# A change to a kernel

A Trainium2 kernel in raw Bass. Each change is traced through the code before it is run; then its result is given, and at the end why.

## The inputs

From the reference program:

~~~python
D_MODEL = 1024
BATCH = 1
SEQ = 512
DEPTH = 1
CHUNK = 64
Q_BLOCK = 128
CONV_DIM = D_MODEL // 2
CONV_WIDTH = 3
N_HEADS = 8
NOPE_DIM = 64
ROPE_DIM = 32
V_DIM = 64
Q_LORA = 384
KV_LORA = 256
ROPE_THETA = 10000.0
D_FF = 2816
PLE_DIM = 256
EPS = 1e-6
QK_DIM = NOPE_DIM + ROPE_DIM
SPLIT_SIZES = (CONV_DIM, CONV_DIM, CONV_DIM, Q_LORA, KV_LORA, ROPE_DIM, D_MODEL, D_MODEL)
N_IN = CONV_DIM * 3 + Q_LORA + KV_LORA + ROPE_DIM + 2 * D_MODEL
DEPTH_2 = 2
N_A_LAYERS = DEPTH_2 // 2
N_B_LAYERS = DEPTH_2 - N_A_LAYERS
MEM_LEN = 256
MEM_HEADS = 4
MEM_HEAD_DIM = 64
MEM_W = MEM_HEADS * MEM_HEAD_DIM
MIX_W = D_MODEL
MAIN_W = MIX_W - MEM_W
GLA_HEADS = 4
GLA_DV = MAIN_W // GLA_HEADS
GLA_DK = GLA_DV // 2
GLA_RANK = 16
GLA_GATE_NORM = 16.0
GLA_CHUNK = 16
NSA_HEADS = 12
NSA_GROUPS = 4
NSA_HEAD_DIM = MAIN_W // NSA_HEADS
NSA_REP = NSA_HEADS // NSA_GROUPS
CMP_BLOCK = 32
CMP_STRIDE = 16
CMP_HIDDEN = 128
SEL_BLOCK = 64
SEL_TOPK = 16
WINDOW = 512
Q_BLOCK_2 = 64
def setup_inputs(seed=0):
    out = dict(first_inputs(seed))
    for name, value in second_inputs(seed + 1).items():
        if name != "x":
            out[name + "_2"] = value
    return out
def setup_inputs(seed=0):
    import zlib
    import numpy as np
    out = dict(_drawn_inputs(seed))
    spreads = {}
    factors = {'g_q_lat': 8.0,
     'g_kv_lat': 7.558,
     'b_ffn_conv': 7.341,
     'mem_2': 2.972,
     'norm_mix_2': 8.0,
     'norm_mem_2': 8.0,
     'w_mem_kv_2': 2.954,
     'norm_ffn_2': 8.0,
     'conv_b_2': 8.0,
     'gla_w_gate_up_2': 4.158,
     'gla_b_gate_2': 37.217,
     'gla_out_norm_2': 8.0,
     'kv_norm_2': 24.841,
     'cmp_pos_2': 32.265,
     'cmp_b1_2': 176.815,
     'cmp_b2_2': 200.0,
     'rel_bias_2': 12.988,
     'final_norm_2': 22.89}
    for name, (base, spread) in spreads.items():
        noise = np.random.default_rng([zlib.crc32(name.encode()), seed]).standard_normal(out[name].shape)
        drawn = base * np.exp(spread * noise) if base else spread * noise
        out[name] = jnp.asarray(drawn.astype(out[name].dtype))
    for name, factor in factors.items():
        out[name] = (out[name] * factor).astype(out[name].dtype)
    return out
~~~

## The kernel

This version passes the check below. Parts that the changes do not touch are left out, as marked.

~~~python
from contextlib import ExitStack
import numpy as np
import concourse.bass as bass
from concourse import mybir
P = 128
S = 512
TT = S // P
D = 1024
KD = D // P
EPS = 1e-6
NEG = -1e30
CONV = 512
# ... lines 13 to 17 left out
F_DIM = 2816
KF_ = F_DIM // P
PLE = 256
MEM = 256
MH, MDH = 4, 64
GH, GDK, GDV, GR = 4, 96, 192, 16
NH, NG, NDH = 12, 4, 64
REP = NH // NG
CMP_B, CMP_S, CMP_H = 32, 16, 128
# ... lines 27 to 32 left out
LEVELS = 7
# ... lines 34 to 46 left out
    units, at = [], UNIT
# ... lines 48 to 54 left out
def _cols(w, first, n=P):
# ... lines 56 to 66 left out
    def tiles(w, firsts, n=P):
# ... lines 68 to 82 left out
    at = 3 * CONV
# ... lines 84 to 109 left out
    for first in range(2 * nk, 2 * nk + 2 * nv, 256):
# ... lines 111 to 131 left out
    at, where = 0, {}
# ... lines 133 to 144 left out
def columns(a):
    out = np.zeros((P, N_COL), np.float32)
    def put(name, v, step=1, shift=0):
        m = np.asarray(v, np.float32).reshape(-1, P).T
        at = COL[name] + shift
# ... lines 150 to 159 left out
    for name, w, b in (("ffn0", a["conv_ffn_w"][0], a["b_ffn_conv"][0]),
                       ("ffn1", a["conv_w_2"][0], a["conv_b_2"][0]),
                       ("ffn2", a["conv_w_2"][1], a["conv_b_2"][1])):
        for half in range(2):
            part = slice(half * F_DIM, (half + 1) * F_DIM)
# ... lines 165 to 172 left out
        at = COL[f"pos{i}"]
        out[:, at:at + LP] = a["cmp_pos_2"][i].reshape(LP, P).T
        at = COL[f"w2_{i}"]
# ... lines 176 to 180 left out
    half = ROPE // 2
# ... lines 182 to 216 left out
def decay_tables():
    t, i = np.arange(P)[:, None], np.arange(P)[None, :]
    sums, masks = [(t > i) | (i == P - 1)], [np.eye(P)]
    for lv in range(1, LEVELS + 1):
        b = 2 ** lv
        mid = i // b * b + b // 2 - 1
        late = i > mid
        sums.append(np.where(late, (t > mid) & (t <= i), (t > i) & (t <= mid)))
        if lv < LEVELS:
            masks.append((t // b == i // b) & (t % b < b // 2) & (i % b >= b // 2))
    sums.append(t <= i)
# ... lines 228 to 237 stand in the diff
           + 8 + 4 + 4 + 4 + 9 + 8 + U_FFN_UP + U_FFN_DOWN)
U_LATENT = 34 + 3 + 2 + 4
U_MEMORY = U_LATENT + 4 + 8 + 4 + U_FFN_UP + U_FFN_DOWN + 2 + 8 + 4 + 11 + 12
U_BRANCH = U_MEMORY + 8 + U_FFN_UP + U_FFN_DOWN + 8 + 4 + 9 + 4
class Count:
    def __init__(self, eng):
        self.eng, self.n, self.loop = eng, {}, None
    def did(self, ins, sem, wait=True):
        ins.then_inc(sem, 1)
        self.n[sem] = self.n.get(sem, 0) + 1
        if wait:
            self.eng.wait_ge(sem, self.at(sem))
    def tell(self, sem):
        self.eng.sem_inc(sem, 1)
        self.n[sem] = self.n.get(sem, 0) + 1
    def at(self, sem):
        n = self.n.get(sem, 0)
        if self.loop is None:
            return n
        i, start, per = self.loop
        return i * per[sem] + n if sem in per else n
# ... lines 259 to 262 left out
        for sem, n in self.n.items():
# ... lines 264 to 267 left out
def build_program(nc, weights, x_t, p_t, mem_t, cols, rws, positions, rel, wgate, consts, chunk, buckets,
                  sums, masks, out):
    ctx = ExitStack()
    base = [17408]
    def fix(name, shape, dt=F32):
# ... lines 273 to 294 left out
    mkt, mv = zip(*[(fix(f"mkt{i}", [P, 2, MEM]), fix(f"mv{i}", [P, 2, MH * MDH])) for i in range(2)])
# ... lines 296 to 298 left out
    decay = fix("decay", [P, GH * TT])
# ... lines 300 to 302 left out
    def put(name, shape, at, dt=F32):
        assert arena + at + int(np.prod(shape[1:])) * 4 <= 229344, (name, arena, at)
        return nc.alloc_sbuf_tensor_at(name, shape, dt, offset=arena + at)
    stat = put("stat", [P, 2, 3, 8], 90 * KB + 512)
# ... lines 307 to 337 left out
    qg = put("qg", [P, GH, S], 0)
    kg = put("kg", [P, GH, S], 8 * KB)
    vg = put("vg", [P, TT, GH * GDV], 16 * KB)
    gg = put("gg", [P, TT, GH * GDV], 28 * KB)
    lahi = put("lahi", [P, TT, GH * GDK], 40 * KB, F32R)
    lalo = nc.alloc_sbuf_tensor_at("lalo", [P, TT, GH * GDK], F32R, offset=u_at + 4128)
# ... lines 344 to 347 left out
    dm = put("dm", [P, N_SUMS, P], 70 * KB, F32R)
    mk = put("mk", [P, N_MASKS, P], 74 * KB + 512)
    mq1 = put("mq1", [P, 2, S], 78 * KB)
# ... lines 351 to 357 left out
    s_m = [put("s_m0", [P, 2, TT, MEM], 28 * KB), put("s_m1", [P, 2, TT, MEM], 46 * KB)]
# ... lines 359 to 378 left out
    zhi = [put(f"zhi{j}", [P, LP, NG * NCMP], at * KB, F32R) for j, at in enumerate((62, 78))]
    zlo = [put(f"zlo{j}", [P, LP, NG * NCMP], at * KB, F32R) for j, at in enumerate((70, 54))]
# ... lines 381 to 390 stand in the diff
    ident, ones = const[:, 0:P], const[:, P:2 * P]
    def C(name, i=0, n=1, p=slice(None)):
# ... lines 393 to 406 stand in the diff
    mark = {}
    zeros = rstd_m[:, :]
# ... lines 409 to 417 left out
        for pair in range(HA // 2):
# ... lines 419 to 422 left out
        for pair in range(MH // 2):
# ... lines 424 to 432 left out
    def branch_couples():
        def half(e):
            return slice(e * NDH, (e + 1) * NDH)
        def small(pairs):
            n = len(pairs)
            items, turns = [], []
            for e in range(2):
# ... lines 440 to 443 left out
                first, last = 2 * pairs[0] + e, 2 * pairs[-1] + e + 1
# ... lines 445 to 449 left out
        for pair in range(NH // 2):
# ... lines 451 to 462 left out
    class Plan:
# ... lines 464 to 489 left out
        def turn(self, g):
# ... lines 491 to 495 left out
        at = sum(len(x["src"]) for x in c["turns"][0][:k]) * P
        return at, at + len(c["turns"][0][k]["src"]) * P
    def readers(c, k):
        before, (a0, a1) = c["latest"], place(c, k)
# ... lines 500 to 504 left out
        before, x = c["held"], c["items"][e][j]
# ... lines 506 to 521 left out
            sp.wait_ge(sem["w_split"], j - RAW + 1)
# ... lines 523 to 525 left out
                sp.wait_ge(sem["w_split"], i * RING + (j - RAW + 1))
                load(i * RING + j, j)
        for unit in range(N_UNITS // RING * RING, N_UNITS):
            sp.wait_ge(sem["w_split"], unit - RAW + 1)
            load(unit, unit % RING)
        for k in range(KD):
            sp.wait_ge(sem["out_ready"], k + 1)
            sp.dma_start(out[:, k, :], h[:, k, :]).then_inc(sem["out_done"], 16)
        sp.wait_ge(sem["out_done"], 16 * KD)
    @block.gpsimd
    def _(pool):
        def split(unit, j, turn, used):
            pool.wait_ge(loaded[j], turn)
            if used is not None:
                pool.wait_ge(sem["w_used"], used)
            pool.sem_inc(sem["w_open"], 1)
            nc.gpsimd.tensor_scalar(whi[:, j, :], wraw[:, j % RAW, :], 1.0, 1.0, ALU.mult, ALU.mult).then_inc(sem["w_hi"], 1)
            pool.wait_ge(sem["w_hi"], unit + 1)
            nc.gpsimd.tensor_tensor(wlo[:, j, :], wraw[:, j % RAW, :], plain(whi[:, j, :]),
                                    ALU.subtract).then_inc(sem["w_split"], 1)
# ... lines 546 to 556 left out
        def normalise(plan, s):
            for g in plan.steps():
# ... lines 559 to 562 left out
                for e in range(2):
# ... lines 564 to 568 left out
                    else:
                        p_ = s[:, 2 * c["slot"] + e, x["off"]:x["off"] + x["n"]]
                        r = stat[:, c["slot"], 2, 2 * j + e:2 * j + e + 1]
                        ins = nc.gpsimd.tensor_scalar(p_, p_, r, c["gate"](j, e) if c["gate"] else 1.0, ALU.mult,
                                                      ALU.mult)
                    ins.then_inc(sem["pn_ready"], 1)
# ... lines 575 to 581 stand in the diff
                                    .to_broadcast([P, GH, GDV]), ALU.mult).then_inc(sem["gn_ready"], 1)
        splits(U_MEMORY + RING - 1, U_BRANCH + RING - 1)
# ... lines 584 to 589 left out
    def _(pe):
# ... lines 591 to 598 left out
        def open_tile(tile, turn=None):
            if turn is not None:
                pe.wait_ge(sem["acc_free"], turn)
            elif tile >= 4:
                pe.wait_ge(sem["acc_free"], tile - 3)
# ... lines 604 to 606 left out
                m.then_inc(sem["w_used"], 1)
# ... lines 608 to 621 left out
                    pe.wait_ge(sem["x_ready"], arrivals[k])
# ... lines 623 to 625 left out
                        pe.wait_ge(sem["w_split"], un + 1)
# ... lines 627 to 629 left out
                          sem["acc_ready"] if turn == KD - 1 else None)
                    un += piece % 8 == 7
            t += WIDE
        def stationary(x_hi, x_lo, kts, tiles, n=S, fresh=0, late=None, between=None):
# ... lines 634 to 639 left out
                        pe.wait_ge(sem["w_split"], un + 1)
                    if m == 0 and k < fresh and (late is None or k == 0 or k > late):
                        pe.wait_ge(sem["x_ready"], xs + (k if late is None else max(k, late)) + 1)
# ... lines 643 to 647 left out
                          sem["acc_ready"] if k == kts - 1 else None)
# ... lines 649 to 663 left out
                            pe.wait_ge(sem["w_split"], i * (groups * per) + (un + unit + 1))
                        if fresh and m == 0 and k in fresh:
                            pe.wait_ge(sem["x_ready"], fresh[k])
# ... lines 667 to 669 left out
                              sem["acc_ready"] if k == kts - 1 else None)
            t += turns * groups
            un += turns * groups * per
        def moving(x_hi, x_lo, kts, n, tiles=TT):
# ... lines 674 to 679 left out
                    pe.wait_ge(sem["w_split"], un + 1)
# ... lines 681 to 685 left out
                          sem["acc_ready"] if k == kts - 1 else None)
# ... lines 687 to 689 left out
        def half_moving(half):
# ... lines 691 to 693 left out
            for k in range(KD):
                if k % 4 == 0:
                    pe.wait_ge(sem["w_split"], un + k // 4 + 1)
                slot, c = (un + k // 4) % RING, k % 4 * 256
                for i in range(2):
                    a = slice((2 * half + i) * P, (2 * half + i + 1) * P)
                    three(bank(t + i, 256), xhi[:, k, a], xlo[:, k, a], whi[:, slot, c:c + 256],
                          wlo[:, slot, c:c + 256], k == 0, k == KD - 1, half and k % 4 == 0 and i == 0,
                          sem["acc_ready"] if k == KD - 1 else None)
            un += 2 * half
            t += 2
        def sum_features(n, cols_=S):
            nonlocal bc, ss
            ss += n
            pe.wait_ge(sem["ss_added"], ss)
# ... lines 709 to 715 stand in the diff
                .then_inc(sem["bc_ready"], 1)
            bc += 1
        def sum_tokens(tiles=TT):
            nonlocal bc
            pe.wait_ge(sem["rs_ready"], bc)
# ... lines 721 to 725 left out
        def memory(layer, between):
# ... lines 727 to 730 left out
            for k in range(KD):
                pe.wait_ge(sem["x_ready"], xs + k + 1)
                if k % 2 == 0:
                    pe.wait_ge(sem["w_split"], un + 1)
# ... lines 735 to 737 left out
                first, last = k == 0, k == KD - 1
                done = sem["acc_ready"] if last else None
# ... lines 740 to 749 left out
            t += 4
            xs += KD
# ... lines 752 to 758 stand in the diff
                c, j = plan.round(g)
                if c is None:
# ... lines 761 to 763 left out
                for e in range(2):
                    item = c["item"] + 2 * j + e
                    if item - plan.first["item"] < 4:
                        pe.wait_ge(sem["acc_free"], opened - (opened - 1 - item) % 4)
# ... lines 768 to 783 left out
            def turn(g):
# ... lines 785 to 787 left out
                for e in range(2):
                    items, x = c["items"][e], c["turns"][e][k]
                    pe.wait_ge(sem["pn_ready"], c["item"] + 2 * (len(items) - 1) + e + 1)
                    last = plan.turn(g - 1)
# ... lines 792 to 798 left out
                    for b, a in enumerate(x["src"]):
                        if c["kind"] == "small":
                            o, of = sc[0:x["width"], e, b * P:(b + 1) * P], a
                        else:
                            o, of = sc[:, e, b * P:(b + 1) * P], s[:, 2 * c["slot"] + e, a:a + P]
                        m = nc.tensor.transpose(o, of, ident)
                    m.then_inc(sem["t_ready"], 1)
            def values(g):
# ... lines 807 to 810 left out
                last = k == len(c["turns"][0]) - 1
# ... lines 812 to 861 left out
                             start=True, stop=True).then_inc(sem["acc_ready"], 1)
# ... lines 863 to 877 left out
        pe.wait_ge(sem["x_ready"], xs + HA // 2)
# ... lines 879 to 889 left out
        pe.wait_ge(sem["x_ready"], xs + 2)
# ... lines 891 to 904 left out
        for i in range(TT):
            open_tile(t)
            nc.tensor.matmul(bank(t, GH * GDK), lr[0:GR, i * P:(i + 1) * P], wg[0:GR, :],
                             start=True, stop=True).then_inc(sem["acc_ready"], 1)
            t += 1
        stationary(xhi, xlo, KD, 4)
        for hd in range(GH):
            open_tile(t)
            for i in range(TT):
                w = slice(i * P, (i + 1) * P)
# ... lines 915 to 934 stand in the diff
                    pe.wait_ge(sem["mn_ready"], 2 * pair + e + 1)
                    if pair:
                        pe.wait_ge(sem["mc_ready"], 2 * b + e + 1)
# ... lines 938 to 940 left out
                    m.then_inc(sem["mt_ready"], 1)
        def memory_values(pair):
            nonlocal t
            open_tile(t)
            for b in range(2):
                for e in range(2):
                    pe.wait_ge(sem["mc_ready"], 4 * pair + 2 * b + e + 1)
# ... lines 948 to 951 left out
            m.then_inc(sem["acc_ready"], 1)
            t += 1
            mark["memory", pair] = t
        def filler():
            nonlocal halves
# ... lines 957 to 985 stand in the diff
                                                ident[0:GDK, 0:GDK])
                    elif lv == LEVELS:
                        m = nc.tensor.matmul(acc[0:P // 2, t % 4, i * P // 2:(i + 1) * P // 2],
                                             fb[:, i * P:i * P + P // 2], fb[:, i * P + P // 2:(i + 1) * P],
                                             start=True, stop=True)
                    else:
                        m = nc.tensor.matmul(acc[:, t % 4, i * P:(i + 1) * P], fb[:, i * P:(i + 1) * P],
# ... lines 993 to 999 stand in the diff
            pe.wait_ge(sem["acc_free"], mark["filled", 6])
            for tiles in ((0, 1), (2,)):
                open_tile(t)
                for i in tiles:
                    m = nc.tensor.matmul(acc[0:GDK, t % 4, i % 2 * GDV:(i % 2 + 1) * GDV],
                                         kout[:, i, hd * GDK:(hd + 1) * GDK], vg[:, i, hd * GDV:(hd + 1) * GDV],
                                         start=True, stop=True)
                m.then_inc(sem["acc_ready"], 1)
# ... lines 1008 to 1016 stand in the diff
        memory_values(0)
        memory_turns(1)
        filler()
        memory_values(1)
# ... lines 1021 to 1048 stand in the diff
                m = nc.tensor.matmul(og_bank[i][hd], at_[:, hd, w], vg[:, i, vcols], start=True, stop=i == 0)
                if i:
                    m = nc.tensor.matmul(og_bank[i][hd], qg[0:GDK, hd, w], st[i - 1][0:GDK, vcols], start=False,
                                         stop=True)
                if hd % 2:
                    m.then_inc(sem["o_ready"], 1)
        mark["og"] = t
        def og_turn(i):
            nonlocal t
            pe.wait_ge(sem["og_ready"], i + 1)
            for first, last in ((0, 4), (4, 6)):
# ... lines 1060 to 1063 left out
                m.then_inc(sem["acc_ready"], 1)
# ... lines 1065 to 1083 left out
        pe.wait_ge(sem["x_ready"], xs + 2)
# ... lines 1085 to 1096 left out
        m.then_inc(sem["acc_ready"], 1)
# ... lines 1098 to 1101 left out
                         stop=True).then_inc(sem["acc_ready"], 1)
# ... lines 1103 to 1108 left out
        m.then_inc(sem["acc_ready"], 1)
# ... lines 1110 to 1116 left out
        pe.wait_ge(sem["x_ready"], xs)
# ... lines 1118 to 1122 left out
    def _(dve):
# ... lines 1124 to 1128 left out
        V = nc.vector
        def take(p=P, cols_=S):
            i = t if n.loop is None else n.loop[0] * n.loop[2][sem["acc_free"]] + t
            dve.wait_ge(sem["acc_ready"], i + 1)
            return acc[0:p, t % 4, 0:cols_]
        def give(ins):
            nonlocal t
            n.did(ins, sem["acc_free"])
            t += 1
        def did(ins):
            n.did(ins, sem["dve_step"])
        def split(hi, lo, src, gain=None):
            if gain is None:
                did(V.tensor_copy(hi, src))
                n.did(V.tensor_tensor(lo, src, plain(hi), ALU.subtract), sem["x_ready"])
            else:
                did(V.tensor_scalar(hi, src, gain, None, ALU.mult))
                n.did(V.scalar_tensor_tensor(lo, src, gain, plain(hi), ALU.mult, ALU.subtract),
                      sem["x_ready"])
        def add_square(first, cols_=S):
# ... lines 1149 to 1154 left out
                dve.wait_ge(sem["ss_added"], sqs)
                ins = V.tensor_tensor(sqsum[:, 0:cols_], sqsum[:, 0:cols_], s, ALU.add)
            n.did(ins, sem["ss_added"], False)
# ... lines 1158 to 1160 left out
            dve.wait_ge(sem["rs_ready"], rs + 1)
            did(V.reciprocal(to, to))
            rs += 1
        def stage(gain, before=None, squares=True, late=False):
# ... lines 1165 to 1180 left out
                          sem["dve_step"], False)
# ... lines 1182 to 1188 left out
                    n.did(ins, sem["x_ready"], False)
                if k < KD:
                    dve.wait_ge(sem["dve_step"], n.at(sem["dve_step"]))
# ... lines 1192 to 1213 left out
            per = {sem["acc_free"]: 4, sem["u_ready"]: 4, sem["dve_step"]: 4, sem["c_ready"]: 4,
                   sem["fm_ready"]: 2, sem["x_ready"]: 2}
# ... lines 1216 to 1222 left out
                    n.did(V.tensor_tensor(lo, fprod, plain(hi), ALU.subtract), sem["x_ready"])
# ... lines 1224 to 1278 left out
                              sem["dve_step"], False)
                    dve.wait_ge(sem["dve_step"], n.at(sem["dve_step"]))
# ... lines 1281 to 1324 left out
                      sem["x_ready"])
# ... lines 1326 to 1366 left out
            n.did(V.tensor_tensor(ylo[:, i, :], conv[i % 2], plain(yhi[:, i, :]), ALU.subtract), sem["x_ready"])
# ... lines 1368 to 1399 left out
        dve.wait_ge(sem["rs_ready"], rs + 1)
# ... lines 1401 to 1404 left out
        for first, count, gain, root in ((0, 3, "q_lat", rstd2), (3, 2, "kv_lat", rstd3)):
# ... lines 1406 to 1418 left out
            n.did(V.tensor_tensor(qf[rot, i, :], a[rot, :], cs[rot, :], ALU.mult), sem["dve_step"], False)
# ... lines 1420 to 1425 left out
            n.did(V.tensor_scalar(kf[0:NOPE, 2 * i, :], a[0:NOPE, :], -QK ** -0.5, None, ALU.mult), sem["dve_step"], False)
# ... lines 1427 to 1440 left out
            n.tell(sem["x_ready"])
        for i in range(KD):
            a = acc[:, (t0 + i) % 4, :]
            dve.wait_ge(sem["acc_ready"], t0 + i + 1)
# ... lines 1445 to 1469 left out
            n.tell(sem["acc_free"])
# ... lines 1471 to 1503 left out
        flat = "p a b -> p (a b)"
        dve.wait_ge(sem["gl_ln"], 1)
        n.did(V.scalar_tensor_tensor(la[:, :, :].rearrange(flat), la[:, :, :].rearrange(flat), 0.0,
                                     glt[:, :, :].rearrange(flat), ALU.min, ALU.subtract), sem["la_raw"])
        for i in range(2):
            if i == 1:
                dve.wait_ge(sem["lah_ready"], 1)
                n.did(V.tensor_tensor(lalo[:, :, :].rearrange(flat), la[:, :, :].rearrange(flat),
                                      plain(lahi[:, :, :]).rearrange(flat), ALU.subtract), sem["la_ready"], False)
            give(V.scalar_tensor_tensor(mq1[:, i, :], take(), -MDH ** -0.5, rstd[:, :], ALU.mult, ALU.mult))
        halves = 0
        def take_half():
            nonlocal halves
            to = vg if halves < 6 else gg
            c = halves // 2 % 3 * 256
            for i in range(halves % 2 * 2, halves % 2 * 2 + 2):
                give(V.tensor_scalar(to[:, i, c:c + 256], take(P, 256), rstd_t[:, i:i + 1], None, ALU.mult))
            halves += 1
        def tiled(ap, n_=P):
            return ap.rearrange("p (a b) -> p a b", b=n_)
# ... lines 1524 to 1543 stand in the diff
            for e in range(2):
                for i in range(TT):
                    p_ = s_m[pair][:, e, i, :]
                    ins = V.tensor_scalar(p_, p_, stat[:, pair, 2, TT * e + i:TT * e + i + 1], None, ALU.mult)
                    n.did(ins, sem["mn_ready" if i == TT - 1 else "dve_step"], False)
# ... lines 1549 to 1586 stand in the diff
                    n.tell(sem["kout_ready"])
                elif lv == LEVELS:
                    give(V.tensor_copy(to[0:P // 2, :, P // 2:P], tiled(take(P // 2, S // 2), P // 2)))
                else:
                    mask = mk[:, lv:lv + 1, :].bitcast(I32).to_broadcast([P, TT, P])
                    give(V.copy_predicated(to, mask, tiled(take())))
        def states(hd):
            to = slice(hd * GDV, (hd + 1) * GDV)
            a = take(GDK, 2 * GDV)
            did(V.tensor_copy(st[0][0:GDK, to], a[:, 0:GDV]))
            for i in range(1, TT - 1):
                of = a[:, GDV:2 * GDV] if i == 1 else take(GDK, GDV)
                ins = V.scalar_tensor_tensor(st[i][0:GDK, to], st[i - 1][0:GDK, to],
# ... lines 1600 to 1621 stand in the diff
                  sem["x_ready"], False)
        his += 2
        def og_norm(i):
# ... lines 1625 to 1627 left out
            dve.wait_ge(sem["gn_ready"], i + 1)
            for hd in range(GH):
                vcols = slice(hd * GDV, (hd + 1) * GDV)
# ... lines 1631 to 1638 stand in the diff
                a = take(P, (last - first) * P).rearrange("p (c n) -> p c n", n=P)
                to = slice(i * P, (i + 1) * P)
# ... lines 1641 to 1644 left out
                n.tell(sem["x_ready"])
# ... lines 1646 to 1658 left out
        def windows(j):
# ... lines 1660 to 1665 left out
            flat = "p a b -> p (a b)"
# ... lines 1667 to 1701 left out
        n.tell(sem["gates_raw"])
# ... lines 1703 to 1712 left out
        n.tell(sem["kc_ready"])
        did(V.memset(vcw[:, :, :].rearrange("p a b -> p (a b)"), 0.0))
        a = take(NCMP, NG * NDH).rearrange("p (g d) -> p g d", d=NDH)
        for pair in range(NH // 2):
# ... lines 1717 to 1721 left out
                did(ins)
            else:
# ... lines 1724 to 1730 stand in the diff
            residual(k)
            if k:
# ... lines 1733 to 1741 left out
        for k in range(KD):
            n.did(V.scalar_tensor_tensor(h[:, k, :], h[:, k, :], C("final", k), rstd[:, :], ALU.mult,
                                         ALU.mult), sem["out_ready"])
    @block.scalar
    def _(act):
# ... lines 1747 to 1751 left out
        A = nc.scalar
        def load(to, what, name):
            act.dma_start(to, what).then_inc(sem[name], 16)
        def did(ins):
            n.did(ins, sem["act_step"])
# ... lines 1757 to 1761 left out
                act.wait_ge(sem["ss_added"], sqs - 1)
# ... lines 1763 to 1813 left out
        def softmaxes(plan, s, pts, between=None):
            def raised(g):
                c, j = plan.round(g)
                if c is None:
                    return
                for e in range(2):
                    x, item = c["items"][e][j], c["item"] + 2 * j + e
                    act.wait_ge(sem["s_ready"], item + 1)
                    if c["kind"] == "small":
                        ins = A.activation(x["s"], x["s"], ACT.Exp, scale=-1.0)
                    else:
                        p_ = s[:, 2 * c["slot"] + e, x["off"]:x["off"] + x["n"]]
                        st_ = stat[:, c["slot"], :, 2 * j + e:2 * j + e + 1]
                        ins = A.activation(p_, p_, ACT.Exp, scale=-1.0, bias=st_[:, 0, :], accum_out=st_[:, 1, :])
                    n.did(ins, sem["p_ready"], False)
# ... lines 1829 to 1851 left out
        def tiles(x, count=KD):
# ... lines 1853 to 1942 left out
        flat = "p a b -> p (a b)"
        act.wait_ge(sem["in_sums"], 16)
        n.did(A.activation(dm[:, :, :].rearrange(flat), dmf[:, :, :].rearrange(flat), ACT.Copy), sem["dm_ready"])
# ... lines 1946 to 1950 left out
        act.wait_ge(sem["la_raw"], 1)
        n.did(A.activation(lahi[:, :, :].rearrange(flat), la[:, :, :].rearrange(flat), ACT.Copy), sem["lah_ready"], False)
        def memory_raised(pair):
            for half in range(2):
                for e in range(2):
                    act.wait_ge(sem["ml_ready"], 4 * pair + 2 * half + e + 1)
                    for i in (2 * half, 2 * half + 1):
                        p_, at = s_m[pair][:, e, i, :], slice(TT * e + i, TT * e + i + 1)
# ... lines 1959 to 1964 stand in the diff
                    act.wait_ge(sem["mt_ready"], 4 * pair + 2 * b + e + 1)
# ... lines 1966 to 1995 stand in the diff
        def og_squares(i):
            for hd in range(GH):
                if hd % 2 == 0:
                    act.wait_ge(sem["o_ready"], 2 * i + hd // 2 + 1)
                did(A.activation(sq[:, 0, 0:GDV], og_bank[i][hd], ACT.Square,
                                 accum_out=osum[:, GH * i + hd:GH * i + hd + 1]))
            part = slice(GH * i, GH * (i + 1))
# ... lines 2003 to 2005 left out
        for i in range(TT):
            if i + 1 < TT:
                og_squares(i + 1)
            for first, last in ((0, 4), (4, 6)):
                tile = mark["og"] + 2 * i + first // 4
                act.wait_ge(sem["acc_ready"], tile + 1)
# ... lines 2012 to 2023 left out
        for t in range(NG // 2):
            for g in range(2):
                first = REP * (2 * t + g)
                act.dma_start(toep[:, 2 * REP * t + g:2 * REP * (t + 1):2, :],
                              distances[first:first + REP, P - 1:P - 1 + P * width]
                              .rearrange("h (p n) -> p h n", n=width)[:, :, 0:S]).then_inc(sem["in_toep"], 16)
        nw = NG * NCMP
# ... lines 2031 to 2037 stand in the diff
        squares(tiles(h))
        root(rstd[:, :], D)
        feed_forward("ffn2", ACT.Silu)
# ... lines 2041 to 2075 left out
~~~

## The check

Each version is built for the chip and then run in the instruction-level simulator with its race detector on. The run must end, and the outputs must be finite and agree with the reference within bounds. A version can fail by a data race, a semaphore race, a deadlock, NaN or inf, wrong values, a read of memory that it has not written, or a refusal by the build. The simulator fills memory that was never written with NaN and refuses most reads of bytes that still belong to an earlier tile. The race detector takes semaphore waits and drains, with what follows from them, as order. Queue order serves between TensorE's matmuls and transposes, except in the row-tile case below; on another engine it does not order a compute instruction's write after an earlier compute instruction's read, whatever the distance. It also counts as data races, when nothing orders them, two engines on one PSUM bank and 32-partition quadrant, reads included; two matmuls from different row tiles of one tiling mode into one bank and quadrant; and two Pool instructions in which different Q7 cores both read or both write the same 16 partitions, the cores being counted from each operand's start partition. A wait on an engine's compute instruction covers its earlier compute instructions. Most reads of SBUF or PSUM bytes last written under another tensor's name are refused, padding included.

## Change 1, to the kernel above

~~~diff
--- before.py
+++ after.py
@@ -228,10 +228,10 @@
     return (np.concatenate(sums, 1).astype(np.float32) / 16.0,
             np.concatenate(masks, 1).astype(np.float32))
 N_SUMS, N_MASKS = LEVELS + 2, LEVELS
-G_STEPS = LEVELS // 2 * GH + GH
 G_LAG = 2
-G_FILL = (0, 2, 4, 6, 8, 10, 12, 13)
+G_FILL = (0, 2, 4, 6, 8, 10, 12)
 G_STATE = 4
+G_ROUNDS = ([(part, hd) for part in range(3) for hd in range(GH)] + [(3, 0), (3, 1), (4, 0), (3, 2), (3, 3), (4, 2)])
 U_FFN_UP, U_FFN_DOWN = 2 * KF_, 3 * KD
 N_UNITS = (34 + 3 + 2 + 4 + 4 + 8 + U_FFN_UP + U_FFN_DOWN + 2 + 8
            + 4 + 11 + 12 + 8 + U_FFN_UP + U_FFN_DOWN
@@ -381,10 +381,11 @@
     hid = sq
     acc = ctx.enter_context(nc.psum_tensor("acc", [P, 4, S], F32))
     sc = ctx.enter_context(nc.psum_tensor("sc", [P, 2, S], F32))
-    ptp = ctx.enter_context(nc.psum_tensor("ptp", [P, S], F32))
-    pv = ctx.enter_context(nc.psum_tensor("pv", [P, S], F32))
+    pp = ctx.enter_context(nc.psum_tensor("pp", [P, 2, S], F32))
+    ptp, pv = pp[:, 0, :], pp[:, 1, :]
     pvs = [ptp[:, :], pv[:, :]]
     ebank = [sc[:, 0, :], sc[:, 1, :], ptp[:, :], pv[:, :]]
+    epair = [sc, pp]
     og_bank = [[ebank[i % 2 * 2 + hd // 2][:, hd % 2 * GDV:(hd % 2 + 1) * GDV] for hd in range(GH)] for i in range(TT)]
     conv, fprod = [sc[:, 0, :], sc[:, 1, :]], ptp[:, :]
     distances = nc.dram_tensor("distances", [NH, P * TW], F32, kind="Internal").ap()
@@ -393,14 +394,14 @@
         return col[p, COL[name] + i:COL[name] + i + n]
     def plain(ap):
         return ap.bitcast(F32)
-    names = ("w_open w_split out_ready out_done w_used w_hi acc_free x_ready acc_ready ss_added rs_ready e_free "
+    names = ("w_open w_split out_ready out_done w_used w_hi acc_free x_ready acc_ready ss_added rs_ready "
              "o_free bc_ready sc_ready pn_ready act_copied dve_copied t_ready pv_done r_ready x_dead sc_clear kc_ready valid_in prod_ready tap_ready y_ready yh_ready mix_ready mh_ready in_rel in_bk in_const "
              "qkv_ready lr_ready in_wg in_sums la_ready e_ready g_ready kout_ready st_ready og_ready "
              "hid_ready gln_ready in_toep dve_step sq_ready src_ready u_ready c_ready a_ready v_ready "
              "s_ready p_ready vr_ready in_col in_pos angle_ready sine_ready dist_out gate_in sig_ready "
              "in_chunk in_p ple_sig gl_raw gl_ln in_masks f_ready gates_raw o_raw oroot_ready "
              "gates_ready hid_raw act_step in_row in_mem0 in_mem1 z_done hi_ready kpe_ready q_copied e_copied fm_ready fh_ready "
-             "dm_ready la_raw lah_ready ml_ready me_ready mn_ready mt_ready mc_ready gn_ready o_ready og_free").split()
+             "dm_ready la_raw lah_ready ml_ready me_ready mn_ready mt_ready mc_ready gn_ready o_ready").split()
     sem = {n: ctx.enter_context(nc.semaphore(n)) for n in names}
     loaded = [ctx.enter_context(nc.semaphore(f"w_loaded{j}")) for j in range(RING)]
     in_x = [ctx.enter_context(nc.semaphore(f"in_x{j}")) for j in range(4)]
@@ -575,7 +576,7 @@
         splits(0, U_LATENT + RING - 1)
         normalise(plan_a, s_a)
         splits(U_LATENT + RING - 1, U_MEMORY + RING - 1)
-        pool.wait_ge(sem["gates_ready"], 1)
+        pool.wait_ge(sem["gates_ready"], 2)
         for i in range(TT):
             gates = gg[:, i, :].rearrange("p (h d) -> p h d", d=GDV)
             nc.gpsimd.tensor_tensor(gates, gates, row[:, ROW["onorm"]:ROW["onorm"] + GDV].unsqueeze(1)
@@ -709,7 +710,7 @@
             if bc:
                 pe.wait_ge(sem["rs_ready"], bc)
             if e_done:
-                pe.wait_ge(sem["e_free"], e_done)
+                pe.wait_ge(sem["g_ready"], e_done)
             if pairs_done:
                 pe.wait_ge(sem["o_free"], pairs_done)
             nc.tensor.matmul(pv[:, 0:cols_], ones, sqsum[:, 0:cols_], start=True, stop=True)\
@@ -752,7 +753,7 @@
         def attention(plan, s, pts, between=None):
             nonlocal pairs_done
             if e_done:
-                pe.wait_ge(sem["e_free"], e_done)
+                pe.wait_ge(sem["g_ready"], e_done)
             pe.wait_ge(sem["rs_ready"], bc)
             opened = t
             def scores(g):
@@ -915,20 +916,19 @@
                 m = nc.tensor.matmul(acc[:, t % 4, w], kg[0:GDK, hd, w], qg[0:GDK, hd, w], start=True, stop=True)
             m.then_inc(sem["acc_ready"], 1)
             t += 1
-        def memory_scores(pair):
+        def memory_scores(pair, half):
             nonlocal t
-            for half in range(2):
+            for e in range(2):
+                open_tile(t + e)
+            for i in range(2):
                 for e in range(2):
-                    open_tile(t + e)
-                for i in range(2):
-                    for e in range(2):
-                        p = slice(e * MDH, (e + 1) * MDH)
-                        at = (2 * half + i) * P
-                        m = nc.tensor.matmul(acc[:, (t + e) % 4, i * MEM:(i + 1) * MEM], mq1[p, pair, at:at + P],
-                                             mkt[0][p, pair, :], start=True, stop=True)
-                        if i:
-                            m.then_inc(sem["acc_ready"], 1)
-                t += 2
+                    p = slice(e * MDH, (e + 1) * MDH)
+                    at = (2 * half + i) * P
+                    m = nc.tensor.matmul(acc[:, (t + e) % 4, i * MEM:(i + 1) * MEM], mq1[p, pair, at:at + P],
+                                         mkt[0][p, pair, :], start=True, stop=True)
+                    if i:
+                        m.then_inc(sem["acc_ready"], 1)
+            t += 2
         def memory_turns(pair):
             for b in range(2):
                 for e in range(2):
@@ -957,29 +957,32 @@
             half_moving(halves % 2)
             halves += 1
             mark["filled", halves] = t
-        def decays(step):
+        def decays(turn):
             nonlocal e_done
-            part, hd = divmod(step, GH)
-            tables = dm[:, 2 * part:min(2 * part + 2, N_SUMS), :].rearrange("p a b -> p (a b)")
-            n = tables.shape[-1]
-            tiles = S // n
-            for first in range(0, TT, tiles):
-                if e_done >= 4:
-                    pe.wait_ge(sem["e_free"], e_done - 3)
-                for i in range(tiles):
-                    o = ebank[e_done % 4][0:GDK, i * n:(i + 1) * n]
+            part, first = G_ROUNDS[turn]
+            if turn >= 2:
+                pe.wait_ge(sem["g_ready"], 2 * (turn - 1))
+            for b in range(2):
+                for i in range(TT // 2 if part < 4 else TT):
+                    if part < 4:
+                        hd, tile, tables = first, b * TT // 2 + i, dm[:, 2 * part:2 * part + 2, :]
+                    else:
+                        hd, tile, tables = first + b, i, dm[:, N_SUMS - 1:N_SUMS, :]
+                    tables = tables.rearrange("p a b -> p (a b)")
+                    n = tables.shape[-1]
+                    o = epair[turn % 2][0:GDK, b, i * n:(i + 1) * n]
                     a = slice(hd * GDK, (hd + 1) * GDK)
-                    nc.tensor.matmul(o, lahi[:, first + i, a], tables, start=True, stop=False)
-                    m = nc.tensor.matmul(o, lalo[:, first + i, a], tables, start=False, stop=True)
+                    nc.tensor.matmul(o, lahi[:, tile, a], tables, start=True, stop=False)
+                    m = nc.tensor.matmul(o, lalo[:, tile, a], tables, start=False, stop=True)
                 m.then_inc(sem["e_ready"], 1)
-                e_done += 1
-        def products(step):
+            e_done += 2
+        def products(turn):
             nonlocal t
-            part, hd = divmod(step, GH)
-            for j in range(2):
+            part, hd = G_ROUNDS[turn]
+            for j in range(2 if part < 4 else 0):
                 lv, fb = 2 * part + j, f[0:GDK, hd, j, :]
                 open_tile(t)
-                pe.wait_ge(sem["g_ready"], 2 * step + j + 1)
+                pe.wait_ge(sem["g_ready"], 2 * turn + j + 1)
                 for i in range(TT):
                     if lv == 0:
                         m = nc.tensor.transpose(acc[:, t % 4, i * GDK:(i + 1) * GDK], fb[:, i * P:(i + 1) * P],
@@ -993,7 +996,6 @@
                                              fb[:, i * P:(i + 1) * P], start=True, stop=True)
                 m.then_inc(sem["acc_ready"], 1)
                 t += 1
-            mark["pairs", step] = t
         def additions(hd):
             nonlocal t
             pe.wait_ge(sem["kout_ready"], hd + 1)
@@ -1008,9 +1010,10 @@
                 t += 1
         halves = 0
         for pair in range(2):
-            memory_scores(pair)
-        filler()
-        filler()
+            for half in range(2):
+                memory_scores(pair, half)
+                if (pair, half) != (1, 1):
+                    filler()
         pe.wait_ge(sem["rs_ready"], bc)
         memory_turns(0)
         filler()
@@ -1021,28 +1024,24 @@
         pe.wait_ge(sem["dm_ready"], 1)
         pe.wait_ge(sem["la_ready"], 1)
         pe.wait_ge(sem["mc_ready"], 8)
-        for step in range(G_STEPS):
-            decays(step)
-            if step in G_FILL:
+        for turn in range(len(G_ROUNDS)):
+            decays(turn)
+            if turn in G_FILL:
                 filler()
-            if step >= G_LAG:
-                products(step - G_LAG)
-            if G_STATE <= step < G_STATE + GH:
-                additions(step - G_STATE)
-        for hd in range(GH):
-            decays(G_STEPS + hd)
-        for step in range(G_STEPS - G_LAG, G_STEPS):
-            products(step)
+            if turn >= G_LAG:
+                products(turn - G_LAG)
+            if G_STATE <= turn < G_STATE + GH:
+                additions(turn - G_STATE)
+        products(len(G_ROUNDS) - G_LAG)
         def gla_out(i):
-            if i < 2:
-                pe.wait_ge(sem["e_free"], e_done - 2 + 2 * i)
+            if i == 0:
+                pe.wait_ge(sem["g_ready"], e_done - 2)
+                pe.wait_ge(sem["acc_free"], t)
+            elif i == 1:
+                pe.wait_ge(sem["g_ready"], e_done)
+                pe.wait_ge(sem["st_ready"], GH)
             else:
-                pe.wait_ge(sem["og_free"], i - 1)
-            if i == 0:
-                pe.wait_ge(sem["acc_free"], t)
-            if i == 1:
-                pe.wait_ge(sem["g_ready"], 2 * G_STEPS + GH)
-                pe.wait_ge(sem["st_ready"], GH)
+                pe.wait_ge(sem["og_ready"], i - 1)
             w = slice(i * P, (i + 1) * P)
             for hd in range(GH):
                 vcols = slice(hd * GDV, (hd + 1) * GDV)
@@ -1524,20 +1523,18 @@
         dve.wait_ge(sem["in_masks"], 16)
         for hd in range(GH):
             give(V.tensor_tensor(tiled(at_[:, hd, :]), tiled(take()), mk[:, 0:1, :].to_broadcast([P, TT, P]), ALU.mult))
-        def memory_lowest(pair):
-            for half in range(2):
-                for e in range(2):
-                    a = take()
-                    for j in range(2):
-                        i = 2 * half + j
-                        ins = V.tensor_tensor_reduce(s_m[pair][:, e, i, :], a[:, j * MEM:(j + 1) * MEM], zeros, 1.0,
-                                                     3e38, ALU.add, ALU.min,
-                                                     stat[:, pair, 0, TT * e + i:TT * e + i + 1])
-                        if j == 0:
-                            did(ins)
-                        else:
-                            give(ins)
-                    n.tell(sem["ml_ready"])
+        def memory_lowest(pair, half):
+            for e in range(2):
+                a = take()
+                for j in range(2):
+                    i = 2 * half + j
+                    ins = V.tensor_tensor_reduce(s_m[pair][:, e, i, :], a[:, j * MEM:(j + 1) * MEM], zeros, 1.0,
+                                                 3e38, ALU.add, ALU.min, stat[:, pair, 0, TT * e + i:TT * e + i + 1])
+                    if j == 0:
+                        did(ins)
+                    else:
+                        give(ins)
+                n.tell(sem["ml_ready"])
         def memory_shares(pair):
             dve.wait_ge(sem["me_ready"], 4 * pair + 4)
             did(V.reciprocal(stat[:, pair, 2, :], stat[:, pair, 1, :]))
@@ -1549,38 +1546,48 @@
         def memory_taken(pair):
             give(V.tensor_copy(mo[:, pair, :], take()))
         for pair in range(2):
-            memory_lowest(pair)
-        take_half()
+            for half in range(2):
+                memory_lowest(pair, half)
+                if half:
+                    memory_shares(pair)
+                if (pair, half) != (1, 1):
+                    take_half()
         for pair in range(2):
-            memory_shares(pair)
-        take_half()
-        take_half()
-        memory_taken(0)
-        take_half()
-        memory_taken(1)
-        def decayed(step):
-            part, hd = divmod(step, GH)
+            take_half()
+            memory_taken(pair)
+        def decayed(turn):
+            part, hd = G_ROUNDS[turn]
+            e_ = epair[turn % 2][0:GDK, :, :].rearrange("p b n -> p (b n)")
+            if part == 4:
+                dve.wait_ge(sem["dve_step"], n.at(sem["dve_step"]))
+                for b in range(2):
+                    dve.wait_ge(sem["f_ready"], 2 * turn + b + 1)
+                    n.did(V.tensor_tensor(qg[0:GDK, hd + b, :], e_[:, b * S:(b + 1) * S], qg[0:GDK, hd + b, :], ALU.mult),
+                          sem["g_ready"], False)
+                return
+            e_ = e_.rearrange("p (i a n) -> p i a n", a=2, n=P)
+            q, k = tiled(qg[0:GDK, hd, :]), tiled(kg[0:GDK, hd, :])
             for j in range(2):
-                lv, fb = 2 * part + j, f[0:GDK, hd, j, :]
+                lv, of, to = 2 * part + j, e_[:, :, j, :], tiled(f[0:GDK, hd, j, :])
                 if j == 0:
-                    dve.wait_ge(sem["f_ready"], 2 * step + 2)
+                    dve.wait_ge(sem["f_ready"], 2 * turn + 2)
                 if lv == 0:
-                    n.did(V.tensor_copy(decay[0:GDK, TT * hd:TT * hd + TT], fb[:, P - 1:S:P]), sem["dve_step"], False)
-                    short = tiled(fb)[:, :, 0:P - 1]
-                    did(V.tensor_tensor(short, short, tiled(kg[0:GDK, hd, :])[:, :, 0:P - 1], ALU.mult))
-                    n.did(V.tensor_copy(fb[:, P - 1:S:P], kg[0:GDK, hd, P - 1:S:P]), sem["g_ready"], False)
+                    n.did(V.tensor_copy(decay[0:GDK, TT * hd:TT * hd + TT], of[:, :, P - 1]), sem["dve_step"], False)
+                    n.did(V.tensor_copy(to[:, :, P - 1], k[:, :, P - 1]), sem["dve_step"], False)
+                    n.did(V.tensor_tensor(to[:, :, 0:P - 1], of[:, :, 0:P - 1], k[:, :, 0:P - 1], ALU.mult),
+                          sem["g_ready"], False)
                     continue
                 half = 2 ** (lv - 1)
                 def part_of(x, late):
-                    v = x.rearrange("p (n b) -> p n b", b=2 * half)
-                    return v[:, :, half:2 * half] if late else v[:, :, 0:half]
-                n.did(V.tensor_tensor(part_of(fb, True), part_of(fb, True), part_of(qg[0:GDK, hd, :], True), ALU.mult),
+                    v = x.rearrange("p i (n b) -> p i n b", b=2 * half)
+                    return v[:, :, :, half:2 * half] if late else v[:, :, :, 0:half]
+                n.did(V.tensor_tensor(part_of(to, True), part_of(of, True), part_of(q, True), ALU.mult),
                       sem["dve_step"], False)
-                n.did(V.tensor_tensor(part_of(fb, False), part_of(fb, False), part_of(kg[0:GDK, hd, :], False),
-                                      ALU.mult), sem["g_ready"], False)
-        def placed(step):
-            part, hd = divmod(step, GH)
-            for j in range(2):
+                n.did(V.tensor_tensor(part_of(to, False), part_of(of, False), part_of(k, False), ALU.mult),
+                      sem["g_ready"], False)
+        def placed(turn):
+            part, hd = G_ROUNDS[turn]
+            for j in range(2 if part < 4 else 0):
                 lv, to = 2 * part + j, tiled(at_[:, hd, :])
                 if lv == 0:
                     give(V.tensor_copy(kout[:, :, hd * GDK:(hd + 1) * GDK], tiled(take(P, GH * GDK), GDK)))
@@ -1600,22 +1607,17 @@
                                              decay[0:GDK, TT * hd + i:TT * hd + i + 1], of, ALU.mult, ALU.add)
                 give(ins)
             n.tell(sem["st_ready"])
-        for step in range(G_STEPS):
-            decayed(step)
-            if step in G_FILL:
+        for turn in range(len(G_ROUNDS)):
+            decayed(turn)
+            if turn in G_FILL:
                 take_half()
-                if halves == 12:
+                if halves in (10, 12):
                     n.tell(sem["gates_raw"])
-            if step >= G_LAG:
-                placed(step - G_LAG)
-            if G_STATE <= step < G_STATE + GH:
-                states(step - G_STATE)
-        for step in range(G_STEPS - G_LAG, G_STEPS):
-            placed(step)
-        for hd in range(GH):
-            dve.wait_ge(sem["f_ready"], 2 * G_STEPS + hd + 1)
-            n.did(V.tensor_tensor(qg[0:GDK, hd, :], qg[0:GDK, hd, :], f[0:GDK, hd, 0, :], ALU.mult), sem["g_ready"],
-                  False)
+            if turn >= G_LAG:
+                placed(turn - G_LAG)
+            if G_STATE <= turn < G_STATE + GH:
+                states(turn - G_STATE)
+        placed(len(G_ROUNDS) - G_LAG)
         for pair in range(2):
             dve.wait_ge(sem["hi_ready"], his + pair + 1)
             n.did(V.tensor_tensor(xlo[:, 6 + pair, :], mo[:, pair, :], plain(xhi[:, 6 + pair, :]), ALU.subtract),
@@ -1631,8 +1633,6 @@
                 n.did(V.scalar_tensor_tensor(o_g[:, i, vcols], og_bank[i][hd], ro[:, hd:hd + 1], gg[:, i, vcols],
                                              ALU.mult, ALU.mult),
                       sem["og_ready" if hd == GH - 1 else "dve_step"], False)
-            dve.wait_ge(sem["og_ready"], i + 1)
-            n.tell(sem["og_free"])
         def og_out(i):
             nonlocal his
             for first, last in ((0, 4), (4, 6)):
@@ -1724,7 +1724,7 @@
                 give(ins)
         memory_query(1)
         n.tell(sem["x_dead"])
-        dve.wait_ge(sem["gates_ready"], 2)
+        dve.wait_ge(sem["gates_ready"], 3)
         n.did(V.tensor_scalar(gt[:, 0, 0:NH], gt[:, 0, 0:NH], C("valid"), None, ALU.mult), sem["valid_in"])
         softmaxes(plan_2, s_2, pt_2)
         for k in range(KD):
@@ -1959,6 +1959,10 @@
                         n.did(A.activation(p_, p_, ACT.Exp, scale=-1.0, bias=stat[:, pair, 0, at],
                                            accum_out=stat[:, pair, 1, at]), sem["me_ready" if i % 2 else "act_step"],
                               False)
+        def gates(part, first, last):
+            act.wait_ge(sem["gates_raw"], part)
+            g = gg[:, :, first:last]
+            n.did(A.activation(g, g, ACT.Silu), sem["gates_ready"])
         def memory_copied(pair):
             for b in range(2):
                 for e in range(2):
@@ -1966,30 +1970,20 @@
                     if pair:
                         act.wait_ge(sem["acc_ready"], mark["memory", pair - 1])
                     n.did(A.activation(pt_m[:, e, b, :], ebank[2 * b + e], ACT.Copy), sem["mc_ready"], False)
-        def raised(step):
-            part, hd = divmod(step, GH)
-            if part:
-                act.wait_ge(sem["acc_ready"], mark["pairs", step - GH])
-            for half in range(2 if step < G_STEPS else 1):
-                e = 2 * step + half if step < G_STEPS else G_STEPS + step
-                act.wait_ge(sem["e_ready"], e + 1)
-                if step < G_STEPS:
-                    to = f[0:GDK, hd, :, half * 2 * P:(half + 1) * 2 * P].rearrange("p a (i n) -> p i a n", n=P)
-                    of = ebank[e % 4][0:GDK, :].rearrange("p (i a n) -> p i a n", a=2, n=P)
-                else:
-                    to, of = f[0:GDK, hd, 0, :], ebank[e % 4][0:GDK, :]
-                n.did(A.activation(to, of, ACT.Exp), sem["f_ready"])
-                n.tell(sem["e_free"])
+        def raised(turn):
+            for b in range(2):
+                e_ = epair[turn % 2][0:GDK, b, :]
+                act.wait_ge(sem["e_ready"], 2 * turn + b + 1)
+                n.did(A.activation(e_, e_, ACT.Exp), sem["f_ready"], False)
         for pair in range(2):
             memory_raised(pair)
         for pair in range(2):
             memory_copied(pair)
-        for step in range(G_STEPS + GH):
-            raised(step)
-            if step == G_STEPS - 2:
-                act.wait_ge(sem["gates_raw"], 1)
-                n.did(A.activation(gg[:, :, :].rearrange(flat), gg[:, :, :].rearrange(flat), ACT.Silu),
-                      sem["gates_ready"])
+        for turn in range(len(G_ROUNDS)):
+            raised(turn)
+            if turn == 9:
+                gates(1, 0, S)
+        gates(2, S, GH * GDV)
         act.wait_ge(sem["acc_ready"], mark["filled", 12])
         for pair in range(2):
             n.did(A.activation(xhi[:, 6 + pair, :], mo[:, pair, :], ACT.Copy), sem["hi_ready"], False)
@@ -2031,7 +2025,7 @@
         for j in range(2):
             act.wait_ge(sem["hid_raw"], j + 1)
             n.did(A.activation(hid[:, j, 0:nw], hid[:, j, 0:nw], ACT.Silu), sem["hid_ready"])
-        act.wait_ge(sem["gates_raw"], 2)
+        act.wait_ge(sem["gates_raw"], 3)
         n.did(A.activation(gt[:, :, :].rearrange(flat), gt[:, :, :].rearrange(flat), ACT.Sigmoid),
               sem["gates_ready"])
         softmaxes(plan_2, s_2, pt_2)
~~~

### Trace

**Step 1. The hunks.**
- Constants: `G_STEPS` goes; `G_FILL` drops to 7 entries; `G_ROUNDS` lists 12 + 6 = 18 turns.
- PSUM: `ptp` and `pv` become the two banks of one tensor `pp`; `epair = [sc, pp]`.
- Semaphores: `e_free` and `og_free` go.
- Pool waits `gates_ready` 2 instead of 1.
- PE: `sum_features` and `attention` wait `g_ready`. `memory_scores` goes by half, with fillers between. `decays`, `products` and `gla_out` are rewritten.
- DVE: `memory_lowest` goes by half, and shares and half takes are interleaved. `decayed` reads PSUM. The separate qg tail goes, as does the `og_free` tell.
- ACT: the gate Silu is split in two, and `raised` is in place in PSUM. Later gate counts go from 2 to 3.

**Step 2. Do fillers and takes pair up in number and order?**
PE calls 3 fillers among the scores, one before each `memory_values`, and 7 in the loop: 12. DVE calls `take_half` 3 + 2 + 7 = 12 times.
PE tile order is scores(0,0), fill, scores(0,1), fill, scores(1,0), fill, scores(1,1), fill, values 0, fill, values 1. DVE takes lowest(0,0), half, lowest(0,1), half, lowest(1,0), half, lowest(1,1), half, taken 0, half, taken 1. These agree, because `memory_shares` consumes no tile.
In the loop both sides go filler, products/placed(turn-2), additions/states(turn-4). The last calls are products(16) and placed(16). Turn 17 is part 4 and has no products on either side.

**Step 3. Can the earlier `memory_shares(0)` hang?**
It waits `me_ready` 4. ACT gives two per half once `ml_ready` reaches 1..4, and both halves of pair 0 have told by then. For pair 1 it waits 8, after `ml_ready` 8. PE is not needed for either, so this closes.

**Step 4. vg and gg overlays.**
`s_m0` lies at 28–36 KB under `gg`. The first gg half is take index 6, at turn 2, after `memory_taken(1)`. That take waited on PE work queued behind the transposes of `s_m0`. Indices 0–5 write vg at 16–28 KB, clear of both `s_m` tensors (28–36 and 46–54 KB).
The memory scores use two row tiles, but e = 0 and e = 1 go to banks t and t+1, each opened on `acc_free`.

**Step 5. One turn of PSUM, by hand.**
- Turn 0, PE: after `mc_ready` 8 it writes sc bank 0 with tiles 0,1 and sc bank 1 with tiles 2,3, each tile 2×128 wide. `e_ready` goes to 1, 2.
- ACT: `act.wait_ge(sem["e_ready"], 2 * turn + b + 1)`, then Exp in place on that bank only, fp32. PE may be in the other bank, which is allowed.
- DVE: `f_ready` 2, then reads both banks. Flattened, 1024 = 4 tiles × 2 tables × 128, which matches `"p (i a n)"`.
- Turn 2, PE: waits `g_ready` 2, which is both levels of turn 0. Turn 17 waits 32, which is turn 15.

The wait on the DVE increment covers earlier DVE reads, and DVE waited for ACT, so sc has no unordered access. Completed groups sharing a bank do no harm: each group's two matmuls run before the next start clears the bits, and the Trainium skill's PSUM page says that only bits are cleared, not data.

**Step 6. Part 4.**
Turn 14 puts heads 0 and 1 in the two banks of sc: `hd, tile = first + b, i`, 4 × 128 columns, table 8. DVE waits `f_ready` 29 and reads `e_[:, 0:S]`, bank 0 only, while ACT may be in bank 1. Turn 17 does heads 2 and 3 in pp.
Could qg be overwritten while still read? The level reads of heads 0,1 end at turn 13, those of heads 2,3 at turn 16. The q reads increment `dve_step`, and `dve.wait_ge(sem["dve_step"], n.at(sem["dve_step"]))` orders them before the write. PE's earlier qg·kg reads were taken through `acc_ready`.

**Step 7. f without `mark["pairs"]`.**
DVE now writes f. Turn 4 rewrites head 0 after PE's products(0), whose tiles DVE took in `placed(0)` at turn 2. Turn 12 follows placed(8) at turn 10, and turn 15 follows placed(10) at turn 12. Closed by `take()`.
Every column of f is written: level 0 in 0..126 and 127, the others in late and early halves. The address of f is left out, but its first write now follows ACT's first exponential, where ACT used to write it.

**Step 8. decay to states.**
The copy into `decay` no longer has a `did` close by. In `states(hd)` at turn hd+4, `did(V.tensor_copy(st[0]...` waits the full `dve_step` count before decay is read. That restores the order.

**Step 9. Operands.**
Each new `tensor_tensor` has one PSUM input (`of` or `e_`) and one SBUF input, within the PSUM page's limit of one. The patterns are partition plus (i, n, b), three free dims, fitting the three 3-D patterns that the Vector pages give. All start at partition 0. ACT writes fp32 to PSUM, a 4-byte dtype.

**Step 10. Output banks.**
`gla_out(0)` writes sc, last used by turn 16: `g_ready` 34 = `e_done - 2`. `gla_out(1)` writes pp: 36, turn 17, which also finishes qg. `gla_out(2)` waits `og_ready` 1, the last head of og_norm(0); earlier heads precede it on DVE. `gla_out(3)` waits 2.
The ACT squares come before the root that og_norm uses; that wait is among left-out lines. The removed DVE self-wait went only with the tell, and `og_turn` still waits `og_ready`.

**Step 11. Gates.**
Takes 6–9 fill columns 0..511, told at turn 8 (halves 10); takes 10–11 fill 512..767, told at turn 12. ACT waits for 1 after turn 9, and DVE needs only turn 8's exponentials, so there is no cycle. The second Silu is after the loop. Pool's 2 covers both, and the later waits become 3. Pool's splits up to `U_MEMORY + RING - 1` need only fillers, the last at turn 12. Left-out users of these semaphores cannot be checked.

**Step 12. PE/DVE cycle check at turn 8.**
decays(8) waits `g_ready` 14, turn 6. The filler opens on earlier gives, and products(6) waits 14. DVE decayed(8) needs ACT's turn 8, which needs decays(8), already issued. Progress holds.

**Step 13. Weighing.**
No fault is found in the printed lines. The riskiest new access is the in-place exponential in PSUM read by DVE and overwritten two turns later; it is closed by `pe.wait_ge(sem["g_ready"], 2 * (turn - 1))`. Residual risk lies in left-out lines that use renumbered counts or aliased buffers. The forecast is a pass.

Verdict before the run: it passes the check (chance of passing: 84 in 100).

### Result

The version passed the check. It also gave the right result on a Trainium2 chip.

## Why change 1 passed

A near version failed with a data race:

~~~text
RaceCondition: Single-core race (core 0)
WRITE(qg_106) without proper synchronization with prior op READ(qg_106) which is DVE instruction #860, but this WRITE is only synchronized with DVE instructions through #859.
Prior Instruction I-9840 : DVE TensorTensor wait:S[f_ready]>=34 out=[dt.float32@f_112_set+3104:[[4096, 96], [64, 8], [1, 32]]] in=[dt.float32@sc_set+32:[[1024, 96], [256, 4], [64, 2], [1, 32]], dt.float32@qg_106_set+1568:[[2048, 96], [64, 8], [1, 32]]] op=AluOpType.mult  update:S[dve_step]++1
[cut]
~~~

From that version to this one:

~~~diff
--- before.py
+++ after.py
@@ -1560,4 +1560,5 @@
             e_ = epair[turn % 2][0:GDK, :, :].rearrange("p b n -> p (b n)")
             if part == 4:
+                dve.wait_ge(sem["dve_step"], n.at(sem["dve_step"]))
                 for b in range(2):
                     dve.wait_ge(sem["f_ready"], 2 * turn + b + 1)
~~~

The easiest break was the in-place decay of `qg` in the part 4 turns. In turn 16, which is (3, 3), `decayed` reads `qg` of head 3. Turn 17, which is (4, 2), overwrites heads 2 and 3. `placed(14)` gives nothing, so no DVE self-wait falls between the two.

The message names the read: `f_ready` 34 is turn 16, and offset 1568 is 3 × 512 + 32, the late part of level 6 in head 3. The write is likely turn 17's product for head 3. It is ordered only through instruction #859, likely the last `give` of `placed(13)`. Head 2's reads, in turn 15, come before that give.

The differing line, `dve.wait_ge(sem["dve_step"], n.at(sem["dve_step"]))`, makes the write wait for the late-part reads of both levels, which all increment `dve_step`. The early parts read `kg`. Turn 14 is already covered by the gives of `placed(11)`, after head 1's reads in turn 13.

The deciding rule is the check's own: outside TensorE, queue order does not order a compute instruction's write after an earlier compute instruction's read.

The trace in hindsight. Step 6 decided it: it asked whether `qg` could be overwritten while still read, put the last reads of heads 2 and 3 at turn 16, and quoted the wait that closes it. Step 13 ranked the PSUM exponential as riskiest; the near version broke at step 6's place. The run settles, for the simulator, the in-place PSUM use of step 5, the operands of step 9 and the progress of step 12. Step 7 on the address of `f`, step 10 on the root wait, and step 11 on Pool's splits and other semaphore users rested on left-out lines.

To carry over. When a Vector operation is made to overwrite its own input and turns are reordered, list the last read of each slice and find, between it and the write, a semaphore wait that covers that read (on its own increment or on that of a later Vector compute instruction) or an explicit drain, including turns whose usual waits drop out.
